# A change to a kernel

A Trainium2 kernel in raw Bass. Each change is traced through the code before it is run; then its result is given, and at the end why.

## The inputs

From the reference program:

~~~python
D_MODEL = 1024
BATCH = 1
SEQ = 512
DEPTH = 1
N_HEADS = 16
HEAD_DIM = D_MODEL // N_HEADS
N_MIXERS = 2
CHUNK = 64
LEFT_CHUNKS = 8
BAND = (LEFT_CHUNKS + 1) * CHUNK
REL_CLIP = 128
N_REL = (CHUNK - 1) + REL_CLIP + 1
Q_BLOCK = 128
D_FF = int(math.ceil(D_MODEL * 8 / 3 / 256) * 256)
N_A_LAYERS = (DEPTH + N_MIXERS - 1) // N_MIXERS
RMS_EPS = 1e-6
N_BRANCH = 4
BRANCH_WIDTH = 512
EPS = 1e-6
GM_GROUPS = 4
GM_CHUNK = 128
GM_GROUP_DIM = BRANCH_WIDTH // GM_GROUPS
DSA_HEADS = 4
DSA_HEAD_DIM = BRANCH_WIDTH // DSA_HEADS
DSA_LATENT = 128
IDX_HEADS = 4
IDX_DIM = 64
TOPK_MAX = 256
CONV_WIDTH = 3
FOX_HEADS = 4
FOX_HEAD_DIM = BRANCH_WIDTH // FOX_HEADS
W = BRANCH_WIDTH
IN_SPLITS = (
    W, W, W,
    W, DSA_LATENT, IDX_HEADS * IDX_DIM, IDX_DIM, IDX_HEADS, W,
    W, W, W, W,
    W, W, W, FOX_HEADS, W,
    N_BRANCH * D_MODEL,
)
IN_WIDTH = sum(IN_SPLITS)
_drawn_inputs = setup_inputs
def setup_inputs(seed=0):
    out = dict(first_inputs(seed))
    for name, value in second_inputs(seed + 1).items():
        if name != "x":
            out[name + "_2"] = value
    return out
def setup_inputs(seed=0):
    import zlib
    import numpy as np
    out = dict(_drawn_inputs(seed))
    spreads = {}
    factors = {'g_post_mix': 3.314,
     'g_pre_ffn': 3.199,
     'g_post_ffn': 4.819,
     'norm_g_2': 4.023,
     'gm_ln_g_2': 28.183,
     'gm_ln_b_2': 64.0,
     'gm_b_s_2': 6.193,
     'dsa_kv_g_2': 22.882,
     'dsa_w_uk_2': 4.159,
     'fox_b_f_2': 50.424}
    for name, (base, spread) in spreads.items():
        noise = np.random.default_rng([zlib.crc32(name.encode()), seed]).standard_normal(out[name].shape)
        drawn = base * np.exp(spread * noise) if base else spread * noise
        out[name] = __import__('jax').numpy.asarray(drawn.astype(out[name].dtype))
    for name, factor in factors.items():
        out[name] = (out[name] * factor).astype(out[name].dtype)
    return out
~~~

## The kernel

This version passes the check below. Parts that the changes do not touch are left out, as marked.

~~~python
from contextlib import ExitStack
import numpy as np
import concourse.bass as bass
from concourse import mybir
F32 = mybir.dt.float32
F32R = mybir.dt.float32r
ACT = mybir.ActivationFunctionType
ALU = mybir.AluOpType
AX_X = mybir.AxisListType.X
P = 128
S = 512
TT = S // P
D = 1024
KD = D // P
# ... lines 15 to 19 left out
FC = FF // P
PLAIN, UP_QUADS = 2, 5
HALF_FC = FC // 2
DOWN_CHUNKS = ((0, 4), (4, 8), (8, HALF_FC))
N_DOWN = len(DOWN_CHUNKS)
ST = S // 2
W = 512
KW = W // P
# ... lines 28 to 35 left out
BLK = 2048
RING = 2
PARTS = 4
PLAIN_22, CHAIN_1, CHAIN_2 = 2, 3, 4
AHEAD_SLOT, AHEAD_RAW = 3, 5
# ... lines 41 to 54 left out
PRODUCTS = 7
# ... lines 56 to 59 left out
X, V, Z, Y = range(4)
COLUMN_BANK = (X, Z, V, X, X, X, Z)
# ... lines 62 to 65 left out
G_11, G_12, G_SUM_2, G_SUM_1, G_PAIR, G_SUM_4, G_22 = range(PRODUCTS)
GATE_BANK = (X, V, X, V, X, V, X)
GATE_OPENS = (G_11, G_12, G_SUM_1)
N_BESIDE = 2
QLAT_AT = ((0, 1, 0), (0, 1, 2), (1, 0, 1), (1, 0, 3))
ROW_PARTS = ("11", "12", "22", "21")
ROW_OPERANDS = ("11", "21", "sum1", "22", "sum2", "pair", "sum4")
ROW_LEFT = ("a11", "a12", "s1", "s4", "s2", "s3", "a22")
ROW_BANK = (X, V, Z, Z, X, X, X)
GROUPS = [f"down{b}" for b in range(N_DOWN)] + [f"quad{f}" for f in range(len(GATE_QUADS))] + ["out"]
OUT_OPERANDS = ("21", "sum4", "11", "sum1", "sum2", "pair", "22")
OUT_LEFT = {"a12": (0, 0), "a22": (0, ST), "a11": (KW, 0), "s1": (KW, ST), "s2": (0, 0), "s3": (0, ST), "s4": (KW, 0)}
OUT_BANK = (Z, Y, X, V, X, X, V)
OUT_AHEAD, OUT_RING = (0, 1, 3), (2, 4, 5, 6)
OUT_TILES = (2, 3, 0, 1)
AHEAD_AT = (3, 5)
# ... lines 82 to 91 stand in the diff
           9: [("s3", 0)], 10: [("s3", 1)], 11: [("s3", 2)]}
DOWN_ORDER = [(b, r) for b in range(N_DOWN) for r in range(2)]
DOWN_LAST = [(0, 0), (0, 1), (1, 0), (2, 0), (1, 1), (2, 1)]
def plan():
    first, use, done, n, e, open_blocks = {}, {}, [], 0, 0, 0
    def add(name, blocks, uses):
        nonlocal n, e, open_blocks
        first[name], use[name] = n, e
# ... lines 100 to 136 left out
    for half in range(2):
# ... lines 138 to 142 left out
        for half in range(2 if f >= 2 else 0):
# ... lines 144 to 150 left out
def places():
    slot, loads, at, summed, blocks, ordinary, count = {}, {}, {}, {}, 0, 0, [0] * 5
# ... lines 153 to 197 left out
        g, part = GROUPS.index("out"), OUT_OPERANDS[j]
        if part in SUMS:
# ... lines 200 to 202 left out
    split_at, last = {}, {}
# ... lines 204 to 208 left out
        last[b] = max((o for o in range(b) if split_at[o] == split_at[b]), default=None)
    return slot, loads, at, summed, blocks, split_at, last
SLOT, LOADS, STREAM_AT, SUMMED, N_BLOCKS, SPLIT_AT, BEFORE = places()
# ... lines 212 to 215 left out
U_DSA = U_FOX + BH * TT
N_UNITS = len(UNITS)
# ... lines 218 to 224 left out
NCOL = {n: i for i, n in enumerate(NORMS)}
# ... lines 226 to 239 left out
SCOL = {n: i for i, n in enumerate(SQUARES)}
def build(nc, dram, out):
    ctx = ExitStack()
    with ctx:
        def sb(name, shape, dt=F32):
            return ctx.enter_context(nc.sbuf_tensor(name, shape, dt))
        def sem(name):
            return ctx.enter_context(nc.semaphore(name))
        w_ring = [sb(f"w_raw{i}", [P, BLK]) for i in range(RING)]
        w_hi = [sb(f"w_hi{i}", [P, BLK], F32R) for i in range(RING)]
        w_lo = [sb(f"w_lo{i}", [P, BLK], F32R) for i in range(RING)]
        with nc.sbuf_tensor("xT_f32", [P, 2, KD, S], F32) as xT_f32:
# ... lines 252 to 256 left out
        g_post = sb("g_post", [P, D])
        with nc.sbuf_tensor("act_f32", [P, 2, 3 * KW, S], F32) as act_f32, nc.sbuf_tensor("arena_r", [P, 13576], F32R) as arena_r:
# ... lines 259 to 305 left out
        w_hi, w_lo = [*w_hi, act_hi[:, 6:6 + KW, :].rearrange("p c s -> p (c s)")], [*w_lo, arena_r[:, 2048:2048 + BLK]]
# ... lines 307 to 320 left out
        left_hi, left_lo = ([part[:, 0:6, :].rearrange("p c (x s) -> p (c x) s", s=ST) for part in parts]
                            for parts in ((act_hi, xT_hi), (act_lo, xT_lo)))
# ... lines 323 to 365 left out
        out_x = xT_f32[:, 0, :, :].rearrange("p c s -> p (c s)").rearrange("p (t d) -> p t d", d=D)
        out_m = [view(12040, D), view(8192, D), view(2048, D), view(3072, D)]
        out_junk = view(8192 + D, W)
        bank = [ctx.enter_context(nc.psum_tensor(f"bank{i}", [P, S], F32)) for i in range(4)]
        sc = [ctx.enter_context(nc.psum_tensor(f"sc{i}", [P, S], F32)) for i in range(2)]
# ... lines 371 to 373 left out
        up_bank = [[bank[0], bank[1]], [bank[2], bank[3]], [sc[0], sc[1]]]
# ... lines 375 to 386 left out
        first_rounded, first_rest = sem("first_rounded"), sem("first_rest")
        w_rounded, w_split, w_used = sem("w_rounded"), sem("w_split"), sem("w_used")
# ... lines 389 to 393 left out
        x2_spilled, x2_loaded, aconst_loaded, out_stored = sem("x2_spilled"), sem("x2_loaded"), sem("aconst_loaded"), sem("out_stored")
# ... lines 395 to 400 left out
        xpose_done, xT_rounded, xT_split = sem("xpose_done"), sem("xT_rounded"), sem("xT_split")
# ... lines 402 to 412 left out
        up_full, up_copied, up_added, up_silu, hidden_done = (sem(n) for n in ("up_full", "up_copied", "up_added", "up_silu", "hidden_done"))
# ... lines 414 to 416 left out
        quad_full = sem("quad_full")
# ... lines 418 to 426 left out
        merged_rounded, merged_split = sem("merged_rounded"), sem("merged_split")
        ahead_loaded = [sem(f"ahead_loaded{i}") for i in range(len(OUT_AHEAD))]
        ahead_rounded, ahead_split = sem("ahead_rounded"), sem("ahead_split")
        pool_gained = sem("pool_gained")
        out_left, out_full, out_added = sem("out_left"), sem("out_full"), sem("out_added")
# ... lines 432 to 434 left out
        out_gained, out_a_ready, out_b_ready = sem("out_gained"), sem("out_a_ready"), sem("out_b_ready")
        def freed(e):
            return bank_free[e % 4], e // 4 + 1
        def block_done(eng, b):
            what, count = DONE[b]
            eng.wait_ge({"w_used": w_used, "bank_full": bank_full, "quad_full": quad_full, "up_full": up_full, "down_full": down_full,
                         "out_full": out_full}[what], count)
        def quad_done(eng, f, i, h):
            eng.wait_ge(quad_full, 2 * (PRODUCTS * f + i) + h + 1)
        def bank_half(place):
            return place[:, :].rearrange("p (m s) -> p m s", s=ST)
        def quarter(f, first, tok):
            return [(sig_piece if f else bz_piece)[first // 2 + h][:, :, ST * tok:ST * tok + ST] for h in range(2)]
        def sigmoids(f):
            return 6 * f - 4
        def columns_of(b):
            if FIRST["up0"] <= b < FIRST["a_v"]:
                chunks = KW
                if b >= FIRST["down"]:
                    lo, hi = DOWN_CHUNKS[(b - FIRST["down"]) % N_DOWN]
                    chunks = hi - lo
                return [slice(0, 2 * W), slice(2 * W, W * chunks)]
# ... lines 457 to 464 stand in the diff
        def left_count(name, p):
            return KW + 2 * (list(OUT_LEFT).index(name) - 2) + p + 1
        def last_add(t, half):
            return max(n for n, (_, _, *place) in enumerate(OUT_ADDS) if place == [t, half]) + 1
        def step(steps, n):
            for _ in range(n):
                next(steps, None)
# ... lines 472 to 476 left out
        def part_columns(i):
            return slice(BLK // PARTS * i, BLK // PARTS * (i + 1))
        stream = dram["weights"]
        out_rows = out.rearrange("(t p) d -> p t d", p=P)
        pre_use = {"pre0": 0, "pre1": 1, "pre2": 2}
        def half_at(name, t, j):
            return FIRST_HALVES.index((t, j)) if name == "pre0" else 2 * (TT * pre_use[name] + t) + j
# ... lines 484 to 492 left out
        O_DSA = O_FOX + BH
        block = ctx.enter_context(nc.Block())
        @block.sync
        def _(sp):
            def load(b):
                where = SLOT[b]
                before = [o for o in range(b) if SLOT[o] == where]
                if before:
                    sp.wait_ge(w_split, PARTS * (before[-1] + 1))
# ... lines 502 to 508 left out
            def load_chain(q):
                b = FIRST[f"up{q}"]
                where = SLOT[b, "21"]
# ... lines 512 to 519 left out
            out_tok = out_rows
# ... lines 521 to 587 left out
            sp.dma_start(g_post[:, :], dram["final_g"].partition_broadcast(P)).then_inc(gpost_loaded, 16)
# ... lines 589 to 606 left out
            load_ahead(1)
            loads(quad + 3, FIRST["out"] + 1)
            sp.wait_ge(quad_full, 2 * PRODUCTS * len(QUADS))
            load_ahead(2)
# ... lines 611 to 620 stand in the diff
            nc.gpsimd.memset(ident[:, :], 0.0).then_inc(ident_made, 1)
            nc.gpsimd.memset(cmask[:, :], 0.0).then_inc(masks_made, 1)
            pool.wait_ge(ident_made, 1)
            nc.gpsimd.affine_select(out=ident[:, :], in_=ident[:, :], compare_op=ALU.not_equal, fill=1.0, base=0,
# ... lines 625 to 628 left out
            for place in biases:
                nc.gpsimd.memset(place[0:CHUNK, BIAS_W - CHUNK:BIAS_W], NEG).then_inc(corner_masked, 1)
# ... lines 631 to 635 left out
            def root(name, t):
                n = NCOL[name, t]
                pool.wait_ge(var_done, n + 1)
                nc.gpsimd.tensor_tensor(rstd[:, n:n + 1], var[:, n:n + 1], minus_half[:, :], ALU.pow).then_inc(rstd_done, 1)
# ... lines 640 to 644 left out
            nc.gpsimd.tensor_copy(w_hi[0][:, second], w_raw[0][:, second]).then_inc(second_rounded, 1)
            pool.wait_ge(second_rounded, 1)
            nc.gpsimd.tensor_tensor(w_lo[0][:, second], w_raw[0][:, second], w_hi[0][:, second].bitcast(F32), ALU.subtract).then_inc(second_split, 1)
# ... lines 648 to 650 left out
            def sums_of_weights(g):
# ... lines 652 to 656 left out
                def begin(where, source, done):
                    nc.gpsimd.dma_start(sum_dram[where, :, :], source, max_dma_last_dim=4 * BLK).then_inc(done, 16)
                def add(where, source, done):
                    nc.gpsimd.dma_start(sum_dram[where, :, :], source, accum_op=ALU.add, max_dma_last_dim=4 * BLK).then_inc(done, 16)
# ... lines 661 to 701 left out
            for q in range(UP_QUADS):
                b = FIRST[f"up{q}"]
                pool.wait_ge(up_summed, 2 * q + 2)
                pool.wait_ge(w_split, PARTS * (b + 3 + 1))
# ... lines 706 to 722 left out
                nc.gpsimd.affine_select(out=sel[t][:, P * t:P * (t + 1)], in_=sel[t][:, P * t:P * (t + 1)], compare_op=ALU.is_ge,
                                        fill=ACAUSAL, base=0, pattern=[[-1, P]], channel_multiplier=1).then_inc(score_masked, 1)
            step(weight_sums, 8 * len(GROUPS))
            pool.wait_ge(chain_summed, 16 * 6 * len(GROUPS))
# ... lines 727 to 740 stand in the diff
            def split_parts(b):
                if b >= N_OPERANDS:
                    return
# ... lines 744 to 753 left out
                for i, cols in enumerate(columns_of(b)):
                    if b < RING and i in (0, PARTS // 2):
                        act.wait_ge(w_loaded[b] if i else w_half[b], 16)
                    if (b, i) == (0, 1):
                        continue
                    if (b, i) == (0, 2):
                        act.wait_ge(second_rounded, 1)
                    nc.scalar.activation(w_hi[SPLIT_AT[b]][:, cols], w_raw[SLOT[b]][:, cols], ACT.Copy)\
                        .then_inc(w_rounded, 2 if (b, i) == (0, 2) else PARTS // len(columns_of(b)))
# ... lines 763 to 765 left out
            def read_out(dst, e, func=ACT.Copy):
                act.wait_ge(bank_full, e + 1)
                nc.scalar.activation(dst, bank[e % 4][:, :], func).then_inc(bank_free[e % 4], 1)
# ... lines 769 to 801 left out
            def attention(lo, hi, o_done):
                for i in range(lo, hi + 7):
# ... lines 804 to 827 left out
                    if lo <= i - 3 < hi:
# ... lines 829 to 837 left out
                        else:
                            act.wait_ge(pv_done, u - t - TT + t // 2 * 2 + 2)
                            place = pair_pT[t // 2][:, 0:2 * nk].rearrange("p (j s) -> p j s", s=2 * P)
                            nc.scalar.activation(place[:, :, P * (t % 2):P * (t % 2) + P], tp[:, 0:nk].rearrange("p (j s) -> p j s", s=P),
                                                 ACT.Copy).then_inc(pT_ready, 1)
                    yield
            def bias_load(h):
                if h < HEADS:
                    if h >= 4:
                        act.wait_ge(s_ready, TT * (h - 3))
                    for rows, cols in ((slice(CHUNK, P), slice(0, BIAS_W)), (slice(0, CHUNK), slice(0, BIAS_W - CHUNK))):
                        act.dma_start(biases[h % 4][rows, cols], dram["bias"][h, rows, cols]).then_inc(bias_loaded[h % 4], 16)
            def first_squares(t):
                act.wait_ge(x_tile[t], 16)
# ... lines 852 to 857 stand in the diff
                                         scale=g_cols[:, c:c + 1]).then_inc(first_rounded if c < KW - 1 else xT_rounded, 1)
            act.dma_start(g_rows, dram["g_first"].rearrange("(a b) -> a b", b=P)[0:KW, :]).then_inc(rows_loaded, 16)
            parts = split_parts(0)
# ... lines 861 to 867 left out
            round_xT("pre0", 0, (1,))
            step(parts, 2)
            round_xT("pre0", 1, (1,))
            first_squares(3)
            round_xT("pre0", 2)
            round_xT("pre0", 3)
# ... lines 874 to 887 left out
            def queries_out(i):
                e = USE[f"qk{i}"] + 1
                for c in range(2):
                    act.wait_ge(bank_full, e + 1)
                    nc.scalar.activation(q_st[i % 2][pair[c], c, :], bank[e % 4][pair[c], :], ACT.Copy, scale=HD ** -0.5).then_inc(q_rounded, 1)
# ... lines 893 to 1162 left out
            dsa = attention(U_DSA, N_UNITS, dsa_out)
            def split_ahead(i):
                act.wait_ge(ahead_loaded[i], 16)
                for n in range(PARTS):
                    cols = part_columns(n)
# ... lines 1168 to 1238 left out
            def round_left(name):
                for p in range(2):
# ... lines 1241 to 1244 left out
                    else:
                        act.wait_ge(out_left, 2 * (list(OUT_LEFT).index(name) - 3) + p + 1)
                        if name != "s1":
                            act.wait_ge(out_full, {"s2": 2, "s3": 4, "s4": 6}[name])
                        raw = merged_at[{"s1": "a21", "s2": "a11", "s3": "a21", "s4": "a12"}[name]]
                    nc.scalar.activation(mT_hi[:, chunks, tok], raw[:, 2 * p:2 * p + 2, :], ACT.Copy, scale=-1.0 if name == "s2" else 1.0)\
                        .then_inc(merged_rounded, 1)
# ... lines 1252 to 1268 stand in the diff
            split(FIRST["out"] + 1)
            round_left("s2")
            split(FIRST["out"] + 2)
            round_left("s3")
            round_left("s4")
            split(FIRST["out"] + 3)
            for t in range(2):
                squares_out("finala", t, last_add(t, 0), left)
# ... lines 1277 to 1288 stand in the diff
                if b >= N_OPERANDS:
                    return
                for i, cols in enumerate(columns_of(b)):
                    if (b, i) == (0, 1):
                        continue
                    if (b, i) == (0, 2):
                        dve.wait_ge(second_split, 1)
                    each = PARTS // len(columns_of(b))
                    dve.wait_ge(w_rounded, PARTS * b + each * (i + 1))
                    nc.vector.tensor_tensor(w_lo[SPLIT_AT[b]][:, cols], w_raw[SLOT[b]][:, cols], w_hi[SPLIT_AT[b]][:, cols].bitcast(F32),
                                            ALU.subtract).then_inc(w_split, 2 if (b, i) == (0, 2) else each)
                    yield
            def split(b):
                step(split_parts(b), PARTS)
            def begin_variance(name, t):
                n, first = NCOL[name, t], SCOL[name + "a", t]
                dve.wait_ge(sumsq_done, first + 1)
                nc.vector.tensor_scalar(var[:, n:n + 1], sumsq[:, first:first + 1], 1.0 / D, EPS, ALU.mult, ALU.add).then_inc(var_begun, 1)
            def variance(name, t, width):
                n = NCOL[name, t]
                if name in halves:
                    second = SCOL[name + "b", t]
                    dve.wait_ge(sumsq_done, second + 1)
                    dve.wait_ge(var_begun, TT * halves.index(name) + t + 1)
                    nc.vector.scalar_tensor_tensor(out=var[:, n:n + 1], in0=sumsq[:, second:second + 1], scalar=1.0 / width, in1=var[:, n:n + 1],
                                                   op0=ALU.mult, op1=ALU.add).then_inc(var_done, 1)
                else:
                    only = SCOL[name, t]
                    dve.wait_ge(sumsq_done, only + 1)
                    nc.vector.tensor_scalar(var[:, n:n + 1], sumsq[:, only:only + 1], 1.0 / width, EPS, ALU.mult, ALU.add).then_inc(var_done, 1)
# ... lines 1319 to 1322 left out
            def scale_first(t, h):
                part = slice(W * h, W * h + W)
                if t < 2 and h == 0:
                    n = NCOL["pre0", t]
                    dve.wait_ge(rstd_done, n + 1)
                    nc.vector.tensor_scalar(xn[:, t, part], x_sb[:, t, part], rstd[:, n:n + 1], None, ALU.mult).then_inc(xn_done, 1)
                    return
                if t >= 2:
                    dve.wait_ge(xpose_done, half_at("pre0", t - 2, h) + 1)
                dve.wait_ge(first_gain, 16)
                scale_rows(xn[:, t % 2, part], x_sb[:, t, part], "pre0", t, g_first[:, part]).then_inc(xn_done, 1)
# ... lines 1334 to 1336 left out
                    nc.vector.tensor_scalar(xT_hi[:, c, P * t:P * t + P], xp[half_at("pre0", t, 0)][:, P * c:P * c + P], g_cols[:, c:c + 1], None,
                                            ALU.mult).then_inc(first_rounded if c < KW - 1 else xT_rounded, 1)
# ... lines 1339 to 1342 left out
                    nc.vector.scalar_tensor_tensor(out=xT_lo[:, c, tok], in0=xp[half_at("pre0", t, 0)][:, P * c:P * c + P], scalar=g_cols[:, c:c + 1],
                                                   in1=xT_hi[:, c, tok].bitcast(F32), op0=ALU.mult, op1=ALU.subtract)\
# ... lines 1345 to 1390 left out
            def attention(lo, hi, o_done, o_done_early=None):
                for i in range(lo, hi + 7):
# ... lines 1393 to 1426 left out
                    if lo <= i - 1 < hi:
# ... lines 1428 to 1432 left out
                        nc.vector.tensor_scalar(s_ring[:, u % 4, 0:nk], s_ring[:, u % 4, 0:nk], rinv[:, u % 4:u % 4 + 1], None,
                                                ALU.mult).then_inc(pn_ready, 1)
                    if o_done_early and lo <= i - 5 < hi:
                        o_done_early(i - 5)
                    yield
            dve.wait_ge(rows_turned, 1)
            nc.vector.tensor_copy(g_cols, tp[:, 0:KW]).then_inc(cols_made, 1)
# ... lines 1440 to 1448 stand in the diff
            step(parts, 1)
            split_first(1)
            scale_first(1, 1)
            step(parts, 2)
            variance("pre0", 2, D)
            split_xT("pre0", 0, (1,))
            split_xT("pre0", 1, (1,))
            scale_first(2, 0)
            scale_first(2, 1)
            variance("pre0", 3, D)
            scale_first(3, 0)
            scale_first(3, 1)
            split_xT("pre0", 2)
            split(1)
            split_xT("pre0", 3)
# ... lines 1464 to 1750 left out
            for c in range(2):
                e = USE["qi"] + c
                for p in range(2):
                    dve.wait_ge(qi_rounded, 2 * c + p + 1)
                    last = nc.vector.tensor_tensor(qi_st[pair[1 - p], 2 * c + p, :], bank[e % 4][pair[p], :], qi_st[pair[p], 2 * c + p, :].bitcast(F32),
# ... lines 1756 to 1970 left out
            def split_left(name):
                for p in range(2):
                    chunks, tok = out_left_piece(name, p)
                    raw = merged_at[{"a11": "a11", "s1": "a21", "s2": "a11", "s3": "a21", "s4": "a12"}[name]][:, 2 * p:2 * p + 2, :]
                    hi, lo = mT_hi[:, chunks, tok].bitcast(F32), mT_lo[:, chunks, tok]
# ... lines 1976 to 1980 left out
            def make_left(name):
                plus, minus, op, place, ready = {"s1": ("a22", "a21", ALU.subtract, "a21", None), "s2": ("a21", "a11", ALU.add, "a11", "a11"),
# ... lines 1983 to 1995 left out
            def add_out(n):
                j, r, t, half = OUT_ADDS[n]
                cols, source = slice(W * half, W * half + W), out_bank[OUT_BANK[j]][r % 2][:, :]
                if (j, r) in ((PRODUCTS - 1, 1), (PRODUCTS - 1, 2)):
                    cols, source = slice(W + W // 2 * (r - 1), W + W // 2 * r), out_bank[Z][r - 1][:, 0:W // 2]
# ... lines 2001 to 2005 left out
            def gain_out(t, half):
                cols = slice(W * half, W * half + W)
                dve.wait_ge(gpost_loaded, 16 * 5)
                dve.wait_ge(out_added, last_add(t, half))
                nc.vector.tensor_tensor(out_m[t][:, cols], out_x[:, t, cols], g_post[:, cols], ALU.mult).then_inc(out_gained, 1)
            def norm_out(t, half):
                cols = slice(W * half, W * half + W)
                dve.wait_ge(gpost_loaded, 16 * 5)
                dve.wait_ge(out_added, last_add(t, half))
                scale_rows(out_m[t][:, cols], out_x[:, t, cols], "final", t, g_post[:, cols]).then_inc(out_b_ready, 1)
# ... lines 2016 to 2046 left out
            gain_out(2, 0)
            gain_out(2, 1)
            add_out(13)
            add_out(14)
            begin_variance("final", 2)
            variance("final", 2, D)
            add_out(15)
            begin_variance("final", 3)
            variance("final", 3, D)
            def variance_last(name, signal):
                n, k = NCOL["final", OUT_TILES[-1]], SCOL[name, OUT_TILES[-1]]
                dve.wait_ge(sumsq_done, k + 1)
                dve.wait_ge(var_begun, TT * len(halves) + (signal is var_done))
                nc.vector.scalar_tensor_tensor(out=var[:, n:n + 1], in0=sumsq[:, k:k + 1], scalar=1.0 / D, in1=var[:, n:n + 1],
                                               op0=ALU.mult, op1=ALU.add).then_inc(signal, 1)
            add_out(16)
            norm_out(3, 0)
# ... lines 2064 to 2072 stand in the diff
            def product(ps, hi_l, lo_l, hi_r, lo_r, first, last, onto=False):
# ... lines 2074 to 2079 stand in the diff
                if 0 <= e - USE["a_v"] < 2:
                    pe.wait_ge(down_added, e - USE["a_v"] + 1)
                if 2 <= e - USE["a_v"] < 4:
                    pe.wait_ge(c21_free, e - USE["a_v"] - 1)
                if 0 <= e - USE["branch_d0"] < 4:
                    pe.wait_ge(*((gate_copied, 8 * 2 + 6 + e % 2 + 1) if e % 4 >= 2 else (gate_folded, 6 * 2 + 4 + e % 2 + 1)))
# ... lines 2086 to 2095 stand in the diff
                        step(steps, 1)
            def feature_major(b, e, chunks, kc, rhs_hi, rhs_lo, steps=None, at=((),) * 4):
                for c in range(chunks):
                    open_bank(e + c)
                    feature_chunk(b, e + c, c, kc, rhs_hi, rhs_lo, steps=steps, at=at[c], arriving=c == 0)
            def token_major(first, e, counts, wid, lhs_hi, lhs_lo, before=None, after=None, order=None, rest_last={}):
                blocks = first if isinstance(first, tuple) else tuple(range(first, first + len(counts)))
                total = sum(counts)
                for i, t, *some in order or [(i, t) for i in range(len(counts)) for t in range(TT)]:
                    b, kc, k0 = blocks[i], counts[i], sum(counts[:i])
                    ks = some[0] if some else range(kc)
# ... lines 2107 to 2110 left out
                    for k in ks:
                        if t == 0:
                            pe.wait_ge(w_split, PARTS * b + k * PARTS // max(kc, PARTS) + 1)
                        at = BLK // max(kc, KD // 2) * k
# ... lines 2115 to 2128 left out
                    if (i, t) in rest_last:
                        rest_last[i, t]()
                        for k in ks:
                            at = BLK // max(kc, KD // 2) * k
# ... lines 2133 to 2189 left out
                transpose_tile("pre0", 1, (0,))
# ... lines 2191 to 2196 left out
                transpose_tile("pre0", 0, (1,))
                transpose_tile("pre0", 1, (1,))
# ... lines 2199 to 2202 left out
                transpose_tile("pre0", 2)
# ... lines 2204 to 2206 left out
                transpose_tile("pre0", 3)
# ... lines 2208 to 2217 left out
            def attention(lo, hi, operands, group, begin, finish, joined=None):
                for i in range(lo, hi + 7):
# ... lines 2220 to 2244 left out
                    if not joined and lo <= i - 5 < hi and UNITS[i - 5][2] % 2:
# ... lines 2246 to 2251 left out
                        for j in range(t + 1):
                            first = max(j, t - 1)
                            at = P * (2 * j + first - t + 1)
# ... lines 2255 to 2265 left out
            transpose_tile("pre0", 0, (0,))
# ... lines 2267 to 2279 left out
            def mha_values(g):
# ... lines 2281 to 2285 left out
                for j in range(TT):
                    for c in range(QK_HEADS):
                        h = QK_HEADS * g + c
                        at = head_pT_at[h % 3] + S * j
# ... lines 2290 to 2292 left out
            for i in range(HEADS // QK_HEADS):
                at = (((), ()), (MHA_FIRST_AT, MHA_AT), (MHA_AT, MHA_AT))[min(i, 2)]
# ... lines 2295 to 2310 left out
            for half in range(2):
                tok = slice(S // 2 * half, S // 2 * half + S // 2)
                for i in range(2):
# ... lines 2314 to 2319 left out
                    for c in range(2):
                        if half == 0:
                            open_bank(e + c)
                        at = ((), (((3,), (0,))[c]))[i] if half == 0 else ()
                        feature_chunk(b, e + c, c, KD, xT_hi, xT_lo, tok, full=half == 1, steps=last_tiles, at=at,
                                      arriving=half == 0 and c == 0)
            x_hi, x_lo = ({f"x{k + 1}{t + 1}": part[:, KW * k:KW * k + KW, ST * t:ST * t + ST] for k in range(2) for t in range(2)} for part in (xT_hi, xT_lo))
# ... lines 2327 to 2341 left out
            def up_quad(q):
                for i, name in enumerate(COLUMN_X):
                    where, o = COLUMN_BANK[i], FIRST[f"up{q}"] + i
                    opens = where not in COLUMN_BANK[:i]
                    if name in FORMS:
                        pe.wait_ge(up_split, FORMS.index(name) + 1)
# ... lines 2348 to 2357 stand in the diff
                        last.then_inc(up_full, 1)
            for q in range(UP_QUADS):
                up_quad(q)
# ... lines 2361 to 2364 left out
            for j in range(PRODUCTS):
                opens, order = ROW_BANK[j] not in ROW_BANK[:j], DOWN_LAST if j == PRODUCTS - 1 else DOWN_ORDER
                for b, r in order:
                    o, (lo, hi), place = FIRST["down"] + N_DOWN * j + b, DOWN_CHUNKS[b], down_bank[ROW_BANK[j]][r]
                    if b == 0:
                        down_bank_ready(j, r)
                    if r == 0:
# ... lines 2372 to 2381 stand in the diff
            def tile_ready(i, t, ks):
                pe.wait_ge(xT_rounded if (i, t) == (0, TT - 1) else xT_split, half_at("pre2", t, i) + 1)
            token_major(FIRST["a_v"], USE["a_v"], (4, 4), W, xT_hi, xT_lo, tile_ready,
                        transposes_at("pre2", {(1, 1, 0): 2, (1, 2, 2): 3}),
                        ((0, 0), (0, 1), (1, 0), (1, 1), (0, 2), (1, 2), (0, 3), (1, 3)),
                        {(0, TT - 1): lambda: pe.wait_ge(xT_split, half_at("pre2", TT - 1, 0) + 1)})
# ... lines 2388 to 2446 left out
            small = small_products()
# ... lines 2448 to 2478 left out
            def gate_bank_ready(f, i, h):
# ... lines 2480 to 2505 left out
                if i == G_22:
                    pe.wait_ge(gate_folded, 6 * f + 2 + h + 1)
            def gate_quad(br):
                f = GATE_QUADS[br]
                b = FIRST[f"quad{f}"]
                for i, name in enumerate(GATE_X):
                    o = b + i
                    if name in FORMS:
                        pe.wait_ge(form_split, FORMS.index(name) + 1)
# ... lines 2515 to 2524 stand in the diff
                                if m == 0 and k == 0 and f in (1, 2):
                                    step(dsa, 1)
                                if f == 0 and i == G_22 and (h, m, k) in QLAT_AT:
                                    step(small, 1)
                        last.then_inc(quad_full, 1)
            gate_quad("bz")
            pe.wait_ge(prep_free, N_PREP)
            dsa = attention(U_DSA, N_UNITS, dsa_operands, TT, lambda g: pe.wait_ge(o_free, O_DSA + g), dsa_finish)
# ... lines 2533 to 2542 left out
            def out_bank_ready(j, r):
# ... lines 2544 to 2551 left out
                if j >= 4:
                    pe.wait_ge(out_added, {(4, 0): 5, (4, 1): 6, (5, 0): 9, (5, 1): 10, (6, 0): 7, (6, 1): 2}[j, r])
            for j, name in enumerate(OUT_LEFT):
                opens = OUT_BANK[j] not in OUT_BANK[:j]
                k0, tok0 = OUT_LEFT[name]
                for r in range(2):
                    tok = slice(tok0 + P * r, tok0 + P * r + P)
                    out_bank_ready(j, r)
                    final = (j, r) == (PRODUCTS - 1, 1)
                    for part in range(2 if final else 1):
                        place = out_bank[Z][part][:, 0:W // 2] if final else out_bank[OUT_BANK[j]][r][:, :]
                        for k in range(KW):
                            at = W * k + W // 2 * part
                            cols = slice(at, at + (W // 2 if final else W))
                            if j in OUT_AHEAD:
                                where = AHEAD_SLOT + OUT_AHEAD.index(j)
                                if r == 0:
                                    pe.wait_ge(ahead_split, PARTS * OUT_AHEAD.index(j) + k + 1)
                            else:
                                o = FIRST["out"] + OUT_RING.index(j)
                                where = SPLIT_AT[o]
# ... lines 2573 to 2582 left out
    part = w[rows][:, cols].reshape(-1, P, len(cols)).transpose(1, 0, 2)
# ... lines 2584 to 2587 left out
def weight_stream(a):
# ... lines 2589 to 2592 left out
    def token_blocks(w, rows, cols, step=4):
# ... lines 2594 to 2605 left out
    for q in range(UP_QUADS):
        at = P * (PLAIN + KW * q)
# ... lines 2608 to 2610 left out
    for lo, hi in DOWN_CHUNKS:
# ... lines 2612 to 2615 left out
    def cols(*names):
# ... lines 2617 to 2633 left out
        for half in range(2):
# ... lines 2635 to 2676 left out
~~~

## The check

Each version is built for the chip and then run in the instruction-level simulator with its race detector on. The run must end, and the outputs must be finite and agree with the reference within bounds. A version can fail by a data race, a semaphore race, a deadlock, NaN or inf, wrong values, a read of memory that it has not written, or a refusal by the build. The simulator fills memory that was never written with NaN and refuses most reads of bytes that still belong to an earlier tile. The race detector takes semaphore waits and drains, with what follows from them, as order. Queue order serves between TensorE's matmuls and transposes, except in the row-tile case below; on another engine it does not order a compute instruction's write after an earlier compute instruction's read, whatever the distance. It also counts as data races, when nothing orders them, two engines on one PSUM bank and 32-partition quadrant, reads included; two matmuls from different row tiles of one tiling mode into one bank and quadrant; and two Pool instructions in which different Q7 cores both read or both write the same 16 partitions, the cores being counted from each operand's start partition. A wait on an engine's compute instruction covers its earlier compute instructions. Most reads of SBUF or PSUM bytes last written under another tensor's name are refused, padding included.

## Change 1, to the kernel above

~~~diff
--- before.py
+++ after.py
@@ -82,10 +82,10 @@
 OUT_ADDS = [(0, 0, 0, 0), (0, 1, 1, 0), (1, 0, 2, 0), (1, 1, 3, 0), (2, 0, 0, 0), (2, 1, 1, 0), (3, 0, 2, 1), (3, 1, 3, 1), (4, 0, 0, 1),
             (4, 1, 1, 1), (3, 1, 1, 1), (5, 0, 2, 0), (5, 0, 2, 1), (5, 1, 3, 0), (5, 1, 3, 1), (6, 0, 0, 1), (6, 1, 1, 1), (6, 2, 1, 1)]
 OUT_GAINS = [(2, 0), (2, 1)]
-OUT_POOL_GAINS = [(0, 0), (1, 0)]
+OUT_POOL_GAINS = [(0, 0), (1, 0), (3, 1)]
 MHA_AT, MHA_FIRST_AT, PAIR_AT, ONE_AT = (1, 3, 5, 7), (3, 5, 7), (0, 4), (0,)
 TAIL_AT = (1, 3, 5, 6, 8, 9, 11, 12, 14, 15), (1, 2, 4, 5, 7, 8)
-SMALL_AT = (((1, 3, 4, 6, 7), (1, 3, 5, 7)), ((0, 3, 6), (0, 4)), ((0, 4), (0, 4)), ((), ()))
+SMALL_AT = (((1, 3, 4, 6, 7), (1, 3, 6, 7)), ((0, 3, 6), (0, 4)), ((0, 4), (0, 4)), ((), ()))
 SUMS_FROM = 8
 LEFT_MADE = [("s1", 0), ("s2", 0), ("s1", 1), ("s2", 1), ("s1", 2), ("s2", 2), ("s4", 0), ("s4", 1), ("s4", 2), ("s3", 0), ("s3", 1), ("s3", 2)]
 MAKE_AT = {1: [("s1", 1), ("s2", 1)], 2: [("s1", 2)], 3: [("s2", 2)], 4: [("s4", 0)], 5: [("s4", 1)], 7: [("s4", 2)],
@@ -457,8 +457,6 @@
             return [slice(BLK // PARTS * i, BLK // PARTS * (i + 1)) for i in range(PARTS)]
         def pieces(b):
             return slice(*DOWN_CHUNKS[b])
-        def out_cut(t):
-            return {OUT_TILES[0]: D, OUT_TILES[1]: 0}.get(t, W)
         def out_left_piece(name, p):
             k, tok = OUT_LEFT[name]
             return slice(k + 2 * p, k + 2 * p + 2), slice(tok, tok + ST)
@@ -611,10 +609,13 @@
             sp.wait_ge(x2_spilled, 16)
             sp.dma_start(out_x, x2_tok).then_inc(x2_loaded, 16)
             loads(FIRST["out"] + 1, N_OPERANDS)
-            for t, pieces_done in zip(OUT_TILES[1:], (2, 3, 4)):
-                sp.wait_ge(out_b_ready, pieces_done)
-                sp.dma_start(out_tok[:, t, out_cut(t):D], out_m[t][:, out_cut(t):D]).then_inc(out_stored, 16)
-            sp.wait_ge(out_stored, 16 * 2 * len(OUT_TILES[1:]))
+            sp.wait_ge(out_b_ready, 1)
+            sp.wait_ge(out_a_ready, 2)
+            sp.dma_start(out_tok[:, 3, :], out_m[3][:, :]).then_inc(out_stored, 16)
+            for t in range(2):
+                sp.wait_ge(out_b_ready, t + 2)
+                sp.dma_start(out_tok[:, t, W:D], out_m[t][:, W:D]).then_inc(out_stored, 16)
+            sp.wait_ge(out_stored, 16 * 6)
         @block.gpsimd
         def _(pool):
             nc.gpsimd.memset(minus_half[:, :], -0.5).then_inc(masks_made, 1)
@@ -727,14 +728,17 @@
             pool.wait_ge(pair_summed, 16 * 2 * len(GROUPS))
             nc.gpsimd.drain()
             pool.wait_ge(gpost_loaded, 16 * 5)
-            for t in range(2):
-                if t == 0:
-                    pool.wait_ge(out_added, last_add(0, 0))
-                    pool.wait_ge(merged_split, left_count("s3", 1))
-                else:
-                    pool.wait_ge(out_gained, OUT_GAINS.index((2, 1)) + 1)
-                nc.gpsimd.tensor_tensor(out_m[t][:, 0:W], out_x[:, t, 0:W], g_post[:, 0:W], ALU.mult).then_inc(pool_gained, 1)
-            for t in OUT_TILES:
+            def gain_out(t, half):
+                cols = slice(W * half, W * half + W)
+                pool.wait_ge(out_added, last_add(t, half))
+                nc.gpsimd.tensor_tensor(out_m[t][:, cols], out_x[:, t, cols], g_post[:, cols], ALU.mult).then_inc(pool_gained, 1)
+            pool.wait_ge(merged_split, left_count("s3", 1))
+            gain_out(0, 0)
+            pool.wait_ge(out_gained, OUT_GAINS.index((2, 1)) + 1)
+            gain_out(1, 0)
+            root("final", 2)
+            gain_out(3, 1)
+            for t in OUT_TILES[1:]:
                 root("final", t)
         @block.scalar
         def _(act):
@@ -852,6 +856,7 @@
                 sum_squares("pre0", t, x_sb[:, t, :])
             def round_first(t):
                 act.wait_ge(cols_made, 1)
+                act.wait_ge(xT_rounded, half_at("pre0", t, 0))
                 act.wait_ge(xpose_done, half_at("pre0", t, 0) + 1)
                 for c in range(KW):
                     nc.scalar.activation(xT_hi[:, c, P * t:P * t + P], xp[half_at("pre0", t, 0)][:, P * c:P * c + P], ACT.Copy,
@@ -1252,17 +1257,17 @@
             def squares_out(name, t, n, cols):
                 act.wait_ge(out_added, n)
                 sum_squares(name, t, out_x[:, t, cols], out_junk[:, 0:cols.stop - cols.start])
-            def scale_out(i, t):
+            def scale_out(i, t, part=slice(0, W)):
                 n = NCOL["final", t]
                 act.wait_ge(rstd_done, n + 1)
-                if t < 2:
-                    act.wait_ge(pool_gained, OUT_POOL_GAINS.index((t, 0)) + 1)
+                if t == OUT_TILES[0]:
+                    act.wait_ge(out_gained, OUT_GAINS.index((t, 1)) + 1)
                 else:
-                    act.wait_ge(out_gained, OUT_GAINS.index((t, 1)) + 1)
-                part = slice(0, out_cut(t))
+                    act.wait_ge(pool_gained, OUT_POOL_GAINS.index((t, part.start // W)) + 1)
                 nc.scalar.activation(out_m[t][:, part], out_m[t][:, part], ACT.Copy, scale=rstd[:, n:n + 1]).then_inc(out_a_ready, 1)
-                act.wait_ge(out_a_ready, i + 1)
-                act.dma_start(out_rows[:, t, part], out_m[t][:, part]).then_inc(out_stored, 16)
+                if (t, part) != (OUT_TILES[1], right):
+                    act.wait_ge(out_a_ready, i + 1)
+                    act.dma_start(out_rows[:, t, part], out_m[t][:, part]).then_inc(out_stored, 16)
             left, right = slice(0, W), slice(W, D)
             round_left("a11")
             round_left("s1")
@@ -1277,12 +1282,13 @@
             for t in (2, 3):
                 squares_out("finala", t, last_add(t, 0), left)
                 squares_out("finalb", t, last_add(t, 1), right)
-            scale_out(0, 2)
+            scale_out(0, 2, slice(0, D))
             squares_out("finalb", 0, last_add(0, 1), right)
             squares_out("finalb", 1, last_add(1, 1) - 1, slice(W, W + W // 2))
+            scale_out(1, 3, right)
             squares_out("finalc", 1, last_add(1, 1), slice(W + W // 2, D))
-            scale_out(1, 0)
-            scale_out(2, 1)
+            scale_out(2, 0)
+            scale_out(3, 1)
         @block.vector
         def _(dve):
             def split_parts(b):
@@ -1440,9 +1446,9 @@
             variance("pre0", 0, D)
             scale_first(0, 0)
             variance("pre0", 1, D)
+            scale_first(1, 0)
             dve.wait_ge(cols_made, 1)
             round_first(0)
-            scale_first(1, 0)
             parts = split_parts(0)
             split_first(0)
             scale_first(0, 1)
@@ -2064,9 +2070,8 @@
             variance("final", 0, D)
             add_out(17)
             variance_last("finalb", var_begun)
-            norm_out(3, 1)
+            norm_out(0, 1)
             variance_last("finalc", var_done)
-            norm_out(0, 1)
             norm_out(1, 1)
         @block.tensor
         def _(pe):
@@ -2074,6 +2079,11 @@
                 nc.tensor.matmul(ps, hi_l, hi_r, start=first, stop=False, skip_group_check=onto)
                 nc.tensor.matmul(ps, hi_l, lo_r, start=False, stop=False, skip_group_check=onto)
                 return nc.tensor.matmul(ps, lo_l, hi_r, start=False, stop=last, skip_group_check=onto)
+            def product_high(ps, hi_w, hi_x, lo_x, first):
+                nc.tensor.matmul(ps, hi_w, hi_x, start=first, stop=False, skip_group_check=True)
+                nc.tensor.matmul(ps, hi_w, lo_x, start=False, stop=False, skip_group_check=True)
+            def product_rest(ps, lo_w, hi_x, last):
+                return nc.tensor.matmul(ps, lo_w, hi_x, start=False, stop=last, skip_group_check=True)
             def open_bank(e):
                 if e >= 4:
                     pe.wait_ge(bank_free[e % 4], e // 4)
@@ -2086,10 +2096,12 @@
             def feature_chunk(b, e, c, kc, rhs_hi, rhs_lo, tok=slice(0, S), full=True, steps=None, at=(), arriving=False):
                 for k in range(kc):
                     if arriving and k * PARTS % kc < PARTS:
+                        pe.wait_ge(w_rounded, PARTS * b + k * PARTS // kc + 1)
+                    w = slice(BLK // kc * k + P * c, BLK // kc * k + P * c + P)
+                    product_high(bank[e % 4][:, tok], w_hi[SPLIT_AT[b]][:, w], rhs_hi[:, k, tok], rhs_lo[:, k, tok], k == 0)
+                    if arriving and k * PARTS % kc < PARTS:
                         pe.wait_ge(w_split, PARTS * b + k * PARTS // kc + 1)
-                    w = slice(BLK // kc * k + P * c, BLK // kc * k + P * c + P)
-                    last = product(bank[e % 4][:, tok], w_hi[SPLIT_AT[b]][:, w], w_lo[SPLIT_AT[b]][:, w], rhs_hi[:, k, tok], rhs_lo[:, k, tok],
-                                   k == 0, k == kc - 1)
+                    last = product_rest(bank[e % 4][:, tok], w_lo[SPLIT_AT[b]][:, w], rhs_hi[:, k, tok], k == kc - 1)
                     if full and k == kc - 1:
                         last.then_inc(bank_full, 1)
                     if k in at:
@@ -2348,10 +2360,25 @@
                     moving_hi, moving_lo = (up_form_hi[name], up_form_lo[name]) if name in FORMS else (x_hi[name], x_lo[name])
                     for h in range(2):
                         up_bank_ready(q, i, h)
+                        if h == 0:
+                            for m in range(2):
+                                for k in range(KW):
+                                    if m == 0:
+                                        pe.wait_ge(w_rounded, PARTS * o + k + 1)
+                                    at = W * k + P * m
+                                    product_high(up_bank[where][h][:, ST * m:ST * m + ST], w_hi[SPLIT_AT[o]][:, at:at + P], moving_hi[:, k, :],
+                                                 moving_lo[:, k, :], opens and m == 0 and k == 0)
+                            for m in range(2):
+                                for k in range(KW):
+                                    if m == 0:
+                                        pe.wait_ge(w_split, PARTS * o + k + 1)
+                                    at = W * k + P * m
+                                    last = product_rest(up_bank[where][h][:, ST * m:ST * m + ST], w_lo[SPLIT_AT[o]][:, at:at + P], moving_hi[:, k, :],
+                                                        k == KW - 1)
+                            last.then_inc(up_full, 1)
+                            continue
                         for m in range(2):
                             for k in range(KW):
-                                if h == 0 and m == 0:
-                                    pe.wait_ge(w_split, PARTS * o + k + 1)
                                 at = W * k + P * (2 * h + m)
                                 last = product(up_bank[where][h][:, ST * m:ST * m + ST], w_hi[SPLIT_AT[o]][:, at:at + P], w_lo[SPLIT_AT[o]][:, at:at + P],
                                                moving_hi[:, k, :], moving_lo[:, k, :], opens and m == 0 and k == 0, k == KW - 1, True)
@@ -2372,10 +2399,15 @@
                         pe.wait_ge(lhs_split, N_DOWN * j + b + 1)
                     for k in range(lo, hi):
                         if r == 0:
+                            pe.wait_ge(w_rounded, PARTS * o + k - lo + 1)
+                        tok, cols = slice(P * r, P * r + P), slice(W * (k - lo), W * (k - lo) + W)
+                        nc.tensor.matmul(place[:, :], left_hi[j % 2][:, k, tok], w_hi[SPLIT_AT[o]][:, cols], start=opens and k == 0, stop=False,
+                                         skip_group_check=not opens)
+                        nc.tensor.matmul(place[:, :], left_lo[j % 2][:, k, tok], w_hi[SPLIT_AT[o]][:, cols], start=False, stop=False, skip_group_check=not opens)
+                        if r == 0:
                             pe.wait_ge(w_split, PARTS * o + k - lo + 1)
-                        tok, cols = slice(P * r, P * r + P), slice(W * (k - lo), W * (k - lo) + W)
-                        last = product(place[:, :], left_hi[j % 2][:, k, tok], left_lo[j % 2][:, k, tok], w_hi[SPLIT_AT[o]][:, cols], w_lo[SPLIT_AT[o]][:, cols],
-                                       opens and k == 0, k == HALF_FC - 1, not opens)
+                        last = nc.tensor.matmul(place[:, :], left_hi[j % 2][:, k, tok], w_lo[SPLIT_AT[o]][:, cols], start=False, stop=k == HALF_FC - 1,
+                                                skip_group_check=not opens)
                     last.then_inc(down_full, 1)
                     if j == PRODUCTS - 1 and (b, r) in ((2, 0), (1, 1)):
                         transpose_tile("pre2", r)
@@ -2515,10 +2547,28 @@
                     for h in range(2):
                         gate_bank_ready(f, i, h)
                         place = gate_bank[f][GATE_BANK[i]][h]
+                        if h == 0:
+                            for m in range(2):
+                                for k in range(KW):
+                                    if m == 0:
+                                        pe.wait_ge(w_rounded, PARTS * o + k + 1)
+                                    at = W * k + P * m
+                                    product_high(place[:, ST * m:ST * m + ST], w_hi[SPLIT_AT[o]][:, at:at + P], x_hi[name][:, k, :], x_lo[name][:, k, :],
+                                                 i in GATE_OPENS and m == 0 and k == 0)
+                                    if m == 0 and k == 0 and f in (1, 2):
+                                        step(dsa, 1)
+                                    if f == 0 and i == G_22 and (h, m, k) in QLAT_AT:
+                                        step(small, 1)
+                            for m in range(2):
+                                for k in range(KW):
+                                    if m == 0:
+                                        pe.wait_ge(w_split, PARTS * o + k + 1)
+                                    at = W * k + P * m
+                                    last = product_rest(place[:, ST * m:ST * m + ST], w_lo[SPLIT_AT[o]][:, at:at + P], x_hi[name][:, k, :], k == KW - 1)
+                            last.then_inc(quad_full, 1)
+                            continue
                         for m in range(2):
                             for k in range(KW):
-                                if h == 0 and m == 0:
-                                    pe.wait_ge(w_split, PARTS * o + k + 1)
                                 at = W * k + P * (2 * h + m)
                                 last = product(place[:, ST * m:ST * m + ST], w_hi[SPLIT_AT[o]][:, at:at + P], w_lo[SPLIT_AT[o]][:, at:at + P],
                                                x_hi[name][:, k, :], x_lo[name][:, k, :], i in GATE_OPENS and m == 0 and k == 0, k == KW - 1, True)
~~~

### Trace

1. Hunks in order.
 - Constants: `OUT_POOL_GAINS` gains (3,1); one `SMALL_AT` index moves 5→6. `out_cut` goes.
 - Sync: tile 3 is stored whole after `out_b_ready` 1 and `out_a_ready` 2, then the right halves of tiles 0 and 1.
 - Pool: `gain_out` on (0,0), (1,0), (3,1); `root("final", 2)` comes before the third.
 - Scalar: `round_first` gains a wait on `xT_rounded`; `scale_out` takes a part; tile 3's right half is scaled here.
 - Vector: `scale_first(1, 0)` moves ahead of `round_first(0)`; `norm_out(3, 1)` goes; `norm_out(0, 1)` moves ahead of "finalc".
 - Tensor: `product_high`/`product_rest`; `feature_chunk`, up quads, down and gate quads wait on `w_rounded` for the high weights and `w_split` for the rest.

2. `OUT_ADDS` by index gives last_add: (0,0)=5, (1,0)=6, (2,0)=12, (2,1)=13, (3,0)=14, (3,1)=15, (0,1)=16, (1,1)=18. Pool's new write, `out_m[3][:, 512:1024]`, waits `out_added` 15, so Vector's `add_out(14)`, the last writer of `out_x` there, is complete.

3. Does that write hit bytes still in use? `out_m[3]` is view(3072, D), so the right half is arena 3584..4095, which aliases `w_lo[2]` (2048..4095). Formerly it was written after `add_out(17)`, now possibly while TensorE runs product 6. `gain_out(2, 0)` already wrote 2048..2559 while product 6 could run, with only `out_added` 12 behind it. If product 6 read `w_lo[2]`, its k=0 columns would be those bytes. Its left operand s4 sits at chunks KW..7, and a left buffer laid from arena 0 would have chunk 4 at 2048. So neither is there. Products 0 to 5, except (5,1), are covered by earlier adds, and (5,1) by adds 13 and 14, all within 15. `out_junk` is 9216..9727, disjoint. The full arena map is left out, but the printed lines show no live user.

4. Hand-off of tile 3. Scalar's `scale_out(1, 3, right)` waits `rstd_done` for tile 3 and `pool_gained` index 2 + 1 = 3, which is Pool's third gain. Its in-place scale raises `out_a_ready` to 2, after `scale_out(0, 2, ...)` raised it to 1. Vector's `norm_out(3, 0)` is the first `out_b_ready`. Sync waits for both, so the whole-row DMA is ordered behind both halves.

5. Remaining stores. `norm_out(0, 1)` makes `out_b_ready` 2 and `norm_out(1, 1)` makes 3; Sync's loop waits t+2 = 2, 3. Scalar's `scale_out(2, 0)` waits `pool_gained` 1 and `out_a_ready` 3, `scale_out(3, 1)` waits `pool_gained` 2 and `out_a_ready` 4. Tile 2 waits `out_gained` 2, which covers both halves as `part` is 0..D. DMAs: Sync 3, Scalar 3 (tiles 2, 0, 1); `(3, right)` is skipped. 6 × 16 = 96, matching `16 * 6`. Every output half is stored once.

6. Can the tail deadlock? Pool: gain (0,0), gain (1,0), root 2, gain (3,1), roots 3, 0, 1. Root 2 needs `variance("final", 2)`, after add 14 on Vector. Gain (3,1) needs add 14 too. Vector's `norm_out(3, 0)` after add 16 needs root 3, whose variance is already issued. `variance("final", 0)` needs "finalb" of tile 0, which Scalar issues after `scale_out(0, 2)`, which needs only root 2. Scalar's `scale_out(1, 3, right)` needs root 3 and gain 3, neither depending on "finalc". "finalb" of tile 1 (`out_added` 17) precedes it. `norm_out(0, 1)` needs root 0, whose variance precedes it. No cycle. The square order and hence `sumsq_done` are unchanged.

7. Start of the kernel. `xT_rounded` is raised by Vector's `round_first(0)` and by Scalar's `round_first`. Formerly `scale_first(1, 0)` behind `round_first(0)` ordered them through the transpose; that chain is gone. Is there a semaphore race? If `FIRST_HALVES` begins (0,0), (1,0), as the scaling order shows, Scalar's tile 1 waits `xT_rounded` 1, which only Vector's round can supply. That covers the three earlier `first_rounded` increments as well. The new wait closes it.

8. Does the move starve something? `scale_first(1, 0)` needs rstd of tile 1, from Pool after `variance("pre0", 1)`, which Vector issued just before. The `xn_done` sequence (0,0), (1,0), (0,1), (1,1) is unchanged. TensorE transposing (1,0) uses `xp[half_at(...)]` index 1, while Vector reads index 0. Whether these are distinct banks is in left-out lines; the distinct index is what is printed.

9. `w_rounded` arithmetic. Ordinary block: one per quarter; `feature_chunk` with kc=8 waits 4b+1..4b+4 at k=0,2,4,6. Block 0: Pool does quarter 1 and raises `second_rounded`; Scalar waits on it and raises 2 with quarter 2, giving 1, 3, 4. A wait for 2 passes at 3, with Pool's rounding ordered by Scalar's wait. Quads and down: two pieces of +2; k=0 waits 4o+1 and passes at 4o+2 with columns 0..1023, k=2 waits 4o+3 and passes at 4o+4. The three-chunk down block ends at k-lo=2, in the second piece. Every high weight is written before its read.

10. Low weights. `product_rest` waits `w_split` for k=0..3 in the m=0 pass; m=1 and h=1 follow on the same queue. Down waits for r=0; r=1 of that b follows even in `DOWN_LAST`. Covered.

11. PSUM accumulation. Up h=0: start at m=0, k=0 clears the bank's bits; m=1, k=0 overwrites columns 256..511 with bits clear, the rest adds. By the Trainium skill's "PSUM — Partial Sum Buffer" page, start clears bits of the bank, not data, so there must be no second start: the only one is `m == 0 and k == 0`. All three terms appear once for 8 (m,k) pairs. Down has the same three terms in another order, start on the first. The gate follows the up pattern.

12. Slot reuse: `up_full`, `quad_full` and `down_full` keep one increment per half, on a `product_rest` or low-weight matmul last in issue order. Matmuls complete in program order per "TensorE: Matmul & The Clock Gate", so `block_done` still covers the earlier high reads.

13. Lost implied order: the old `w_split` wait also covered earlier Vector work, such as `xT_lo` splits and bank reads, before the lo_x product. Down waits `lhs_split` at r=0; forms wait `up_split`/`form_split`; gate x parts follow `token_major`'s `xT_split` waits, including `rest_last`. Banks have `open_bank`, `up_bank_ready`, `gate_bank_ready`. The pre1 `xT_split` waits (around `last_tiles`) and the bodies of the ready helpers are left out, so this stays a risk, not a finding.

14. Interleaved steps: `step(dsa, 1)` and the (0,1,0), (0,1,2) small steps now sit before `w_split` waits rather than after, so they need less beforehand; Vector's splits need no later TensorE work. The `SMALL_AT` move keeps four steps inside one chunk, with no feature-chunk increment between k=5 and k=6.

15. Nothing printed fails. The riskiest new access is the lo_x product before `w_split`, closed in the printed parts by `up_split`, `form_split`, `lhs_split` and `xT_split`; next is Pool's write to `out_m[3]`, closed by `pool.wait_ge(out_added, last_add(t, half))`. The forecast is a pass, with residual doubt on waits in left-out lines.

Verdict before the run: it passes the check (chance of passing: 80 in 100).

### Result

The version passed the check. It also gave the right result on a Trainium2 chip.

## Why change 1 passed

A near version failed with a semaphore race:

~~~text
SemaphoreRace: Activation (I-756) increments semaphore 111:first_rounded from 3 to 4 and is not ordered after PE (I-6504)'s wait for it >= 2, which can be met by DVE (I-3057) (incremented it to 2) and also by this update: on hardware the wait may pass after either.
~~~

From that version to this one:

~~~diff
--- before.py
+++ after.py
@@ -857,4 +857,5 @@
             def round_first(t):
                 act.wait_ge(cols_made, 1)
+                act.wait_ge(xT_rounded, half_at("pre0", t, 0))
                 act.wait_ge(xpose_done, half_at("pre0", t, 0) + 1)
                 for c in range(KW):
~~~

The near version broke at the start, where `scale_first(1, 0)` now precedes Vector's `round_first(0)`. Earlier, tile 1's first half was scaled only after that rounding. Scalar's wait on `xpose_done` for tile 1 therefore also covered Vector's `first_rounded` increments. After the move, that wait no longer covers them all.

Both engines raise `first_rounded` for c = 0 to 2 and `xT_rounded` for c = 3. TensorE's wait for `first_rounded` >= 2 is meant for tile 0. In the near version, the message shows DVE's increment to 2 and Activation's from 3 to 4 as two updates that can meet it. The simulator happened to run DVE's first; nothing ordered them.

The differing line, `act.wait_ge(xT_rounded, half_at("pre0", t, 0))`, closes this. For tile 1 the index is likely 1 (`FIRST_HALVES` is left out). Only Vector's fourth tile 0 increment can then meet it, and a wait on an engine's compute instruction covers its earlier compute ones. All three of Vector's `first_rounded` increments thus precede Scalar's first, so Scalar's can no longer be what meets the wait.

The rule, that an increment which a `>=` wait does not count but which could otherwise meet it too must be ordered after that wait or after the increments it counted, fits the message. No chip run of the near version is shown.

The trace in hindsight. Step 7 decided it: it found the lost order and the wait that restores it, resting on a guess about `FIRST_HALVES`.

Step 6 is false in "which needs only root 2": `scale_out(0, 2, ...)` also waits for `out_gained` 2. Vector issues both gains before add 13, so no cycle follows.

Step 9's "Quads and down: two pieces of +2" is likely false for gate quads: `columns_of` halves only blocks from `up0` to before `a_v`. Gate blocks, likely later, have four pieces of +1, and their waits 4o+k+1 still match.

Step 3's arena layout, step 8's banks and step 13's waits rested on left-out lines. Step 14's "need no later TensorE work" was unproved. The pass shows no fault there in the simulator; the chip run gave the right result once.

To carry over. When a producer step is moved ahead of another on its queue, check which semaphore increments of a second engine were ordered only through that queue position, and whether a wait on a shared semaphore can now be met by either engine.
